# A change to a kernel

A Trainium2 kernel in raw Bass. Each change is traced through the code before it is run; then its result is given, and at the end why.

## The inputs

From the reference program:

~~~python
D_MODEL = 1024
BATCH = 1
SEQ = 1024
DEPTH = 1
N_META = 16
CHUNK = 128
Q_BLOCK = 128
PAD = CHUNK - N_META
D_SSD = 2 * D_MODEL
SSD_HEAD_DIM = 64
H_SSD = D_SSD // SSD_HEAD_DIM
SSD_GROUPS = 4
D_STATE = 128
CONV_K = 4
CONV_DIM = D_SSD + 2 * SSD_GROUPS * D_STATE
H_ATT = 16
ATT_HEAD_DIM = 64
D_ATT = H_ATT * ATT_HEAD_DIM
N_COLS = D_SSD + CONV_DIM + H_SSD + D_ATT + 3 * D_ATT + H_ATT + 2 * D_MODEL
EPS = 1e-6
PLE_DIM = 256
HEAD_DIM = 64
DIFF_HEADS = 4
DIFF_QK = 2 * HEAD_DIM
DIFF_V = 2 * HEAD_DIM
DIFF_WIDTH = DIFF_HEADS * DIFF_V
DIL_HEADS = 8
DIL_WIDTH = DIL_HEADS * HEAD_DIM
DIL_PATTERNS = ((128, 1), (512, 4), (2048, 16))
MIX_WIDTH = DIFF_WIDTH + DIL_WIDTH
NORM_EPS = 1e-6
MASK_VALUE = -1e30
IN_SPLIT_SIZES = (
    DIFF_HEADS * DIFF_QK,
    DIFF_HEADS * DIFF_QK,
    DIFF_WIDTH,
    DIL_WIDTH,
    DIL_WIDTH,
    DIL_WIDTH,
    MIX_WIDTH,
)
IN_WIDTH = sum(IN_SPLIT_SIZES)
_drawn_inputs = setup_inputs
def setup_inputs(seed=0):
    out = dict(first_inputs(seed))
    for name, value in second_inputs(seed + 1).items():
        if name != "x":
            out[name + "_2"] = value
    return out
def setup_inputs(seed=0):
    import zlib
    import numpy as np
    out = dict(_drawn_inputs(seed))
    spreads = {}
    factors = {'mix_norm_g_2': 6.635,
     'diff_q_norm_g_2': 8.0,
     'diff_k_norm_g_2': 8.0,
     'lambda_q1_2': 6.07,
     'lambda_k1_2': 4.399,
     'lambda_k2_2': 3.909,
     'diff_sub_norm_g_2': 8.0,
     'dil_q_norm_g_2': 8.0,
     'dil_k_norm_g_2': 8.0,
     'ple_norm_g_2': 8.0}
    for name, (base, spread) in spreads.items():
        noise = np.random.default_rng([zlib.crc32(name.encode()), seed]).standard_normal(out[name].shape)
        drawn = base * np.exp(spread * noise) if base else spread * noise
        out[name] = __import__('jax').numpy.asarray(drawn.astype(out[name].dtype))
    for name, factor in factors.items():
        out[name] = (out[name] * factor).astype(out[name].dtype)
    return out
~~~

## The kernel

This version passes the check below. Parts that the changes do not touch are left out, as marked.

~~~python
import concourse.bass as bass
from concourse import mybir
from contextlib import ExitStack
import math
F32 = mybir.dt.float32
F32R = mybir.dt.float32r
BF16 = mybir.dt.bfloat16
ALU = mybir.AluOpType
ACT = mybir.ActivationFunctionType
P = 128
D = 1024
T = 1024
META = 16
L = META + T
KT = D // P
CH = T // P
# ... lines 17 to 19 left out
EPS = 1e-6
NEG = -1e30
THIRDS = [(0, 348), (348, 696), (696, 1040)]
HALVES = [(META, META + 512), (META + 512, L)]
def chunk_cols(c):
    return (0, META) if c == 0 else (META + P * (c - 1), META + P * c)
USED = []
NUMBERS = 85
def semaphore(nc, ctx, name):
    USED.append(ctx.enter_context(nc.semaphore(name)))
    return USED[-1]
def clear_semaphores(nc):
    if len(USED) < NUMBERS:
        return
    with nc.Block() as block:
        @block.gpsimd
        def _(pool):
            for s in USED:
                pool.sem_clear(s)
    USED.clear()
class Chain:
    def __init__(self, eng, sem, per=0, i=0):
        self.eng, self.sem, self.per, self.i, self.n = eng, sem, per, i, 0
# ... lines 43 to 56 left out
        last = gemm_k(nc, out, w_hi, w_lo, a_hi(k), a_lo(k), k, kk)
# ... lines 58 to 61 left out
class Weights:
    def __init__(self, nc, ctx, src):
        self.nc, self.src, self.base = nc, src, -2
        self.raw = ctx.enter_context(nc.sbuf_tensor("w_raw", [P, 2, KT, P], F32))
        self.hi = ctx.enter_context(nc.sbuf_tensor("w_hi", [P, 2, KT, P], F32R))
        self.lo = ctx.enter_context(nc.sbuf_tensor("w_lo", [P, 2, KT, P], F32R))
        s = lambda n: ctx.enter_context(nc.semaphore("w_" + n))
# ... lines 69 to 71 left out
        self.turns = s("turns")
        self.ready = s("split")
        self.used = s("used")
    def credits(self, eng):
        eng.sem_inc(self.raw_free, 2)
        eng.sem_inc(self.used, 2)
    def load(self, eng, i, per, n):
        m = i * per + (self.base + n + 2)
        eng.wait_ge(self.raw_free, m + 1)
        src = self.src[bass.ds(m, 1)].rearrange("a p k -> (a p) k")
        eng.dma_start(self.raw[:, n % 2].rearrange("p k n -> p (k n)"), src).then_inc(self.loaded[n % 2], 16)
    def split(self, eng, i, per, n):
        m = i * per + (self.base + n + 2)
        r = n % 2
        eng.wait_ge(self.loaded[r], i * (8 * per) + 8 * (self.base + n - r + 2) + 16)
        eng.wait_ge(self.used, m + 1)
        eng.sem_inc(self.turns, 1)
        self.nc.gpsimd.tensor_scalar(self.hi[:, r], self.raw[:, r], 1.0, 1.0, ALU.mult, ALU.mult).then_inc(self.hi_done, 1)
        eng.wait_ge(self.hi_done, m + 1)
        self.nc.gpsimd.tensor_tensor(self.lo[:, r], self.raw[:, r], self.hi[:, r].bitcast(F32),
                                     ALU.subtract).then_inc(self.ready, 1)
        eng.wait_ge(self.ready, m + 1)
        eng.sem_inc(self.raw_free, 1)
    def wait(self, eng, i, per, n):
        eng.wait_ge(self.ready, i * per + (self.base + n + 1))
def norm_phase(nc, K, name, xT, cols, pieces, gain, u_hi, u_lo, keep=None):
    C = cols
    with ExitStack() as ctx:
        sq = ctx.enter_context(nc.sbuf_tensor(name + "_sq", [P, 2, C], F32))
        rs = ctx.enter_context(nc.sbuf_tensor(name + "_rs", [P, C], F32))
        rt = ctx.enter_context(nc.sbuf_tensor(name + "_rt", [P, C], F32))
        un = ctx.enter_context(nc.sbuf_tensor(name + "_un", [P, 2, C], F32))
        s = lambda n: semaphore(nc, ctx, name + n)
        squared, summed, rooted, inverted = s("_squared"), s("_summed"), s("_rooted"), s("_inverted")
        scaled, hi_ok, lo_pool, lo_dve = s("_scaled"), s("_hi"), s("_lo_pool"), s("_lo_dve")
        kept = s("_kept")
        block = ctx.enter_context(nc.Block())
        ps = K.psum
        def low(eng, ops, done, k):
            eng.wait_ge(hi_ok, k + 1)
            ops.tensor_tensor(u_lo[:, k], un[:, k % 2], u_hi[:, k].bitcast(F32), ALU.subtract).then_inc(done, 1)
        @block.sync
        def _(sp):
            if keep is not None:
                for k in range(KT):
                    sp.dma_start(keep[k], xT[:, k]).then_inc(kept, 16)
                sp.wait_ge(kept, 16 * KT)
        @block.scalar
        def _(act):
            for k in range(KT):
                if k >= 2:
                    act.wait_ge(summed, k - 1)
                nc.scalar.activation(sq[:, k % 2], xT[:, k], ACT.Square).then_inc(squared, 1)
            act.wait_ge(summed, KT)
            for j, (a, b) in enumerate(pieces):
                nc.scalar.activation(rt[:, a:b], ps[:, 512 * j:512 * j + b - a], ACT.Sqrt, scale=1.0 / D,
                                     bias=K.eps[:, 0:1]).then_inc(rooted, 1)
            for k in range(KT):
                act.wait_ge(scaled, k + 1)
                nc.scalar.activation(u_hi[:, k], un[:, k % 2], ACT.Copy).then_inc(hi_ok, 1)
        @block.tensor
        def _(pe):
            for k in range(KT):
                pe.wait_ge(squared, k + 1)
                for j, (a, b) in enumerate(pieces):
                    last = nc.tensor.matmul(ps[:, 512 * j:512 * j + b - a], K.ones[:, :], sq[:, k % 2, a:b],
                                            start=(k == 0), stop=(k == KT - 1))
                last.then_inc(summed, 1)
        @block.vector
        def _(dve):
            dve.wait_ge(rooted, len(pieces))
            nc.vector.reciprocal(rs[:, :], rt[:, :]).then_inc(inverted, 1)
            dve.wait_ge(inverted, 1)
            for k in range(KT):
                if k >= 2:
                    dve.wait_ge(lo_pool if k % 2 == 0 else lo_dve, k // 2)
                nc.vector.scalar_tensor_tensor(un[:, k % 2], xT[:, k], gain[:, k:k + 1], rs[:, :],
                                               ALU.mult, ALU.mult).then_inc(scaled, 1)
                if k >= 2 and k % 2 == 0:
                    low(dve, nc.vector, lo_dve, k - 1)
            low(dve, nc.vector, lo_dve, KT - 1)
        @block.gpsimd
# ... lines 154 to 216 stand in the diff
        sb = lambda n, sh, dt=F32: ctx.enter_context(nc.sbuf_tensor(n, sh, dt))
        wraw, whi, wlo = sb("wdf_raw", [P, KT, SM]), sb("wdf_hi", [P, KT, SM], F32R), sb("wdf_lo", [P, KT, SM], F32R)
        brow = sb("dtf_bias", [P, SM])
        arow = sb("a_row", [P, SSD_H])
        aneg = sb("a_neg", [P, SSD_H])
        sgn = sb("dtf_sign", [P, SM])
        names = ["raw", "v", "e", "w", "l", "q", "t", "z", "sp"]
        B = {n: sb("dtf_" + n, [P, NCH, SM]) for n in names}
        adt = sb("adt", [P, NCH, SSD_H])
        acs = sb("acs", [P, NCH, SSD_H])
        alast = sb("alast", [P, NCH, SSD_H])
        fT = sb("fT", [ATT_H, L])
        ncT = sb("ncT", [ATT_H, L])
        onesL = sb("onesL", [ATT_H, L])
        acT = sb("acs_rows", [SSD_H, T])
        eh, el = sb("nc_hi", [ATT_H, L], F32R), sb("nc_lo", [ATT_H, L], F32R)
        s = lambda n: semaphore(nc, ctx, n)
        w_in, w_split, proj, V, A, G, X, pemm, st, rows = (s("dtf_" + n) for n in
            ["loaded", "wsplit", "projected", "dve", "act", "pool", "x", "pe", "stored", "rows"])
        block = ctx.enter_context(nc.Block())
        ps = K.psum
        @block.sync
        def _(sp):
            K.W.credits(sp)
            sp.dma_start(wraw[:, :, :], K.d["wdf"]).then_inc(w_in, 16)
            sp.dma_start(brow[:, :], K.d["dtf_bias"].to_broadcast([P, SM])).then_inc(w_in, 16)
            sp.dma_start(arow[:, :], K.d["a_log"].to_broadcast([P, SSD_H])).then_inc(w_in, 16)
            for n in range(2):
                K.W.load(sp, 0, 0, n)
            sp.wait_ge(X, 1)
            sp.dma_start(K.s["nc"], ncT[:, :]).then_inc(st, 16)
            sp.wait_ge(X, 3)
            sp.dma_start(K.s["ech"][:, 0], eh[:, :].bitcast(F32)).then_inc(st, 16)
            sp.dma_start(K.s["ech"][:, 1], el[:, :].bitcast(F32)).then_inc(st, 16)
# ... lines 251 to 256 stand in the diff
            nc.gpsimd.tensor_copy(whi[:, :, :], wraw[:, :, :]).then_inc(G, 1)
            pool.wait_ge(G, 1)
            nc.gpsimd.tensor_tensor(wlo[:, :, :], wraw[:, :, :], whi[:, :, :].bitcast(F32), ALU.subtract).then_inc(w_split, 1)
            for n in range(2):
                K.W.split(pool, 0, 0, n)
        @block.tensor
        def _(pe):
            pe.wait_ge(w_split, 1)
            for c in range(NCH):
                a, b = chunk_cols(c)
                out = ps[0:b - a, SM * c:SM * (c + 1)]
                for k in range(KT):
                    nc.tensor.matmul(out, u_hi[:, k, a:b], whi[:, k], start=(k == 0), stop=False)
                    nc.tensor.matmul(out, u_hi[:, k, a:b], wlo[:, k], start=False, stop=False)
                    last = nc.tensor.matmul(out, u_lo[:, k, a:b], whi[:, k], start=False, stop=(k == KT - 1))
            last.then_inc(pemm, 1)
            pe.wait_ge(proj, 1)
            nc.tensor.matmul(ps[:, 512:768], K.tri[:, :], adt[:, 1:, :], start=True, stop=True)
            nc.tensor.matmul(ps[0:META, 768:800], K.tri[0:META, 0:META], adt[0:META, 0, :], start=True, stop=True)
            nc.tensor.matmul(ps[:, 1024:1280], K.ones[:, :], adt[:, 1:, :], start=True, stop=True)
            nc.tensor.matmul(ps[:, 1280:1312], K.ones[0:META, :], adt[0:META, 0, :], start=True, stop=True)
            for c in range(NCH):
                a, b = chunk_cols(c)
                last = nc.tensor.transpose(ps[0:ATT_H, 1536 + 512 * (c // 3) + P * (c % 3):1536 + 512 * (c // 3) + P * (c % 3) + b - a],
                                           B["sp"][0:b - a, c, SSD_H:SM], K.ident[0:b - a, 0:b - a])
            last.then_inc(pemm, 1)
            pe.wait_ge(V, 16)
            for c in range(1, NCH):
                last = nc.tensor.transpose(ps[0:SSD_H, 3072 + P * (c - 1):3072 + P * c], acs[:, c, :], K.ident[:, :])
            last.then_inc(pemm, 1)
        @block.scalar
        def _(act):
            act.wait_ge(w_in, 48)
            nc.scalar.activation(aneg[:, :], arow[:, :], ACT.Exp).then_inc(A, 1)
            act.wait_ge(V, 5)
            nc.scalar.activation(B["e"][:, :, :], B["e"][:, :, :], ACT.Exp, scale=-1.0).then_inc(A, 1)
            act.wait_ge(V, 6)
            nc.scalar.activation(B["l"][:, :, :], B["w"][:, :, :], ACT.Ln).then_inc(A, 1)
            act.wait_ge(V, 21)
            for g in range(GROUPS):
                nc.scalar.activation(sm[:, g, 3], sm[:, g, 3], ACT.Exp).then_inc(A, 1)
                nc.scalar.activation(sm[:, g, 4], alast[:, :, HG * g:HG * (g + 1)], ACT.Exp).then_inc(A, 1)
                nc.scalar.activation(sm[:, g, 5], acs[:, :, HG * g:HG * (g + 1)], ACT.Exp).then_inc(A, 1)
        @block.vector
        def _(dve):
# ... lines 302 to 331 left out
            tt(adt[:, :, :], B["sp"][:, :, 0:SSD_H], aneg[:, :].unsqueeze(1).to_broadcast([P, NCH, SSD_H]), ALU.mult).then_inc(proj, 1)
# ... lines 333 to 342 left out
            nc.vector.tensor_tensor_scan(ncT[:, :], onesL[:, :], fT[:, :], 0.0, ALU.mult, ALU.add).then_inc(X, 1)
# ... lines 344 to 346 left out
            nc.vector.scalar_tensor_tensor(el[:, :], ncT[:, :], -0.125, eh[:, :].bitcast(F32), ALU.mult, ALU.subtract).then_inc(X, 1)
# ... lines 348 to 351 left out
                nc.vector.tensor_copy(sm[:, g, 2], B["sp"][:, :, h])
# ... lines 353 to 356 left out
def ssd_phase(nc, K, u_hi, u_lo, sm):
    NCH, NP = CH + 1, 6 * 3
    with ExitStack() as ctx:
        sb = lambda n, sh, dt=F32: ctx.enter_context(nc.sbuf_tensor(n, sh, dt))
# ... lines 361 to 384 left out
        u_ok, sq_ok, norm_sum, rooted, yf_ok, stored = s("u"), s("sq"), s("normsum"), s("rooted"), s("yf"), s("stored")
        dchain = s("dve_chain")
        block = ctx.enter_context(nc.Block())
        ps = K.psum
        bank = lambda n, w=512: ps[:, 512 * n:512 * n + w]
        y_dst = K.s["y"].rearrange("(g f) p t -> g f p t", g=GROUPS)
        @block.sync
        def _(sp):
            sp.dma_start(par[:, :, :], K.d["conv_par"]).then_inc(par_in, 16)
            sp.sem_inc(stored, 16)
            with sp.Fori(0, GROUPS) as g:
                for n in range(10):
                    W.load(sp, g, 10, n)
            sp.wait_ge(stored, 64 * GROUPS + 16)
# ... lines 399 to 496 left out
        def _(act):
# ... lines 498 to 501 left out
            with act.Fori(0, GROUPS) as g:
# ... lines 503 to 537 left out
                for h in range(2):
                    nc.scalar.activation(rms[:, 512 * h:512 * (h + 1)], bank(2 + h), ACT.Sqrt, scale=1.0 / 512,
                                         bias=K.eps[:, 0:1]).then_inc(rooted, 1)
# ... lines 541 to 544 left out
        def _(dve):
# ... lines 546 to 548 left out
            with dve.Fori(0, GROUPS) as g:
# ... lines 550 to 627 left out
                for f in range(4):
                    dve.wait_ge(zsilu, g * 4 + f + 1)
                    tt(feats[:, f, META:L], feats[:, f, META:L], z[:, f], ALU.mult).then_inc(u_ok, 1)
                dve.wait_ge(rooted, g * 2 + 4)
                ch.link(nc.vector.reciprocal(rms[:, :], rms[:, :]))
                dve.wait_ge(sq_ok, g * 4 + 4)
                for f in range(4):
                    stt(feats[:, f, META:L], feats[:, f, META:L], cpg[:, 34 + f:35 + f], rms[:, :], ALU.mult, ALU.mult).then_inc(yf_ok, 1)
                dve.wait_ge(yf_ok, g * 4 + 4)
                assert ch.n == ch.per, ch.n
def ssd_out_phase(nc, K):
    NY = 16
    with ExitStack() as ctx:
        sb = lambda n, sh, dt=F32: ctx.enter_context(nc.sbuf_tensor(n, sh, dt))
# ... lines 642 to 645 left out
        s = lambda n: semaphore(nc, ctx, "so_" + n)
        y_in = [s(f"yin{q}") for q in range(4)]
        hi_ok, lo_ok, done, copied, stored = s("hi"), s("lo"), s("done"), s("copied"), [s("stored0"), s("stored1")]
        block = ctx.enter_context(nc.Block())
        ps = K.psum
# ... lines 651 to 653 left out
        def _(sp):
            with sp.Fori(0, 2) as h:
                for k in range(NY):
                    W.load(sp, h, NY, k)
            for r in range(2):
                sp.wait_ge(stored[r], 16 * 8)
        @block.gpsimd
        def _(pool):
            with pool.Fori(0, 2) as h:
                for n in range(NY):
                    W.split(pool, h, NY, n)
        @block.tensor
        def _(pe):
            with pe.Fori(0, 2) as h:
                for f in range(8):
                    pe.wait_ge(copied, h * 8 + f + 1)
                    for p in range(2):
                        W.wait(pe, h, NY, 2 * f + p)
                        for k in range(KT):
                            if f == 0:
                                pe.wait_ge(lo_ok, h * NY + 8 * p + k + 1)
# ... lines 675 to 678 left out
        def _(act):
            act.sem_inc(copied, 4)
            def fetch(h, q):
                if h == 1:
                    act.wait_ge(lo_ok, 4 * q + 4)
                act.dma_start(yraw[:, 4 * q:4 * q + 4], y_src[h, q]).then_inc(y_in[q], 16)
            def split(h, k):
                act.wait_ge(y_in[k // 4], 16 * h + 16)
                nc.scalar.activation(y_hi[:, k], yraw[:, k], ACT.Copy).then_inc(hi_ok, 1)
# ... lines 688 to 690 left out
            def finish(h, f):
# ... lines 692 to 694 left out
                nc.scalar.activation(res[:, f % 2], ps[:, 512 * (f % 4):512 * (f % 4 + 1)], ACT.Copy).then_inc(copied, 1)
                act.wait_ge(copied, h * 8 + f + 5)
# ... lines 697 to 714 left out
                finish(1, f)
        @block.vector
        def _(dve):
            for k in range(2 * NY):
                dve.wait_ge(hi_ok, k + 1)
                nc.vector.tensor_tensor(y_lo[:, k % NY], yraw[:, k % NY], y_hi[:, k % NY].bitcast(F32), ALU.subtract).then_inc(lo_ok, 1)
def pieces_of(n):
    return [(a, min(a + 512, n)) for a in range(0, n, 512)]
def run_passes(eng, n, one):
    with eng.Fori(0, n // 2 - 1) as i:
        one(i * 2, 0, True)
# ... lines 726 to 734 stand in the diff
    NU = len(units)
    first = lambda h, kb: max(512 * h, P * kb - META)
    rows = lambda h, kb: META if kb == 4 + 4 * h else P
    pieces = [[(0, 0, 144, 0), (1, 0, 272, 144)], [(2, 0, 400, 0), (3, 512, 528, 400)], [(3, 0, 512, 0)],
              [(4, 0, 512, 0)], [(4, 512, 656, 0), (5, 512, 784, 144), (7, 1024, 1040, 416)], [(5, 0, 512, 0)],
              [(6, 0, 512, 0)], [(6, 512, 912, 0)], [(7, 0, 512, 0)], [(7, 512, 1024, 0)]]
    NI, NM = len(pieces), len(pieces) + 2
    opens = {}
    for x in range(NI):
        for i, a, e, o in pieces[x]:
            opens.setdefault(i, (x, a))
# ... lines 746 to 748 left out
    NP, PRE = 13, 12
    cols = {Q0: HALVES[0], Q1: HALVES[1], K0: THIRDS[0], K1: THIRDS[1], K2: THIRDS[2], Z0: HALVES[0], Z1: HALVES[1],
            V0: THIRDS[0], V1: THIRDS[1], V2: THIRDS[2]}
# ... lines 752 to 763 left out
    with ExitStack() as ctx:
        sb = lambda n, sh, dt=F32: ctx.enter_context(nc.sbuf_tensor(n, sh, dt))
        W = K.W
        q_hi, q_lo = sb("f_qhi", [P, 2, T], F32R), sb("f_qlo", [P, 2, T], F32R)
        k_hi, k_lo = sb("f_khi", [P, 2, L], F32R), sb("f_klo", [P, 2, L], F32R)
        vT, zT = sb("f_vT", [P, L]), sb("f_zT", [P, T])
        V = sb("f_v", [P, CH + 1, 3, 64])
# ... lines 771 to 777 left out
        s = lambda n: semaphore(nc, ctx, "f_" + n)
# ... lines 779 to 785 left out
        block = ctx.enter_context(nc.Block())
        ps = K.psum
        ST, MX, OB, FB = 0, 1024, 2048, 3072
# ... lines 789 to 794 left out
        def _(sp):
            def lines(g, r):
                for j in range(2):
                    src = nc_src[g, j:j + 1] if isinstance(g, int) else nc_src[bass.ds(g, 1), j]
                    sp.dma_start(ncb[:, j], src.to_broadcast([P, L])).then_inc(nc_in, 16)
                for j in range(2):
                    src = row_src[g, j] if isinstance(g, int) else row_src[bass.ds(g, 1), j].rearrange("g a l -> (g a) l")
                    sp.dma_start(ek[64 * j + 1:64 * j + 3, r].bitcast(F32), src).then_inc(ek_in[r], 16)
# ... lines 803 to 822 left out
        def _(pool):
            with pool.Fori(0, PAIRS) as h:
                for n in range(4):
                    W.split(pool, h, 4, n)
# ... lines 827 to 833 left out
        def _(pe):
# ... lines 835 to 853 left out
            def turn_values(p, r, u, more=True):
                g = (G0, G1, G2).index(u)
                free_bank(p, u, more)
                bank = bank_of(place(r, u, more), 512)
# ... lines 858 to 861 left out
            def scores(p, r, x):
# ... lines 863 to 873 left out
                c0 = q0 - (P * kb - META)
# ... lines 875 to 973 left out
        def _(act):
            def empty(p, r, u, more=True):
                n = index(p, u, more)
                bank = lambda w: bank_of(place(r, u, more), w)
# ... lines 978 to 980 left out
                if u in (G0, G1, G2):
                    g = (G0, G1, G2).index(u)
                    act.wait_ge(pv_ok, p * NU + (NU + 9 if g == 0 else 13 if g == 1 else 14))
                    m, rs = (4, P) if g < 2 else (1, META)
                    src = bank(512)[0:rs, 0:P * m].rearrange("p (c t d) -> p c t d", c=m, t=2)
# ... lines 986 to 992 left out
                dst = {0: q_hi[:, 1 - r, a - META:b - META], 1: k_hi[:, 1 - r, a:b], 2: zT[:, a - META:b - META], 3: vT[:, a:b]}[tile[u]]
                nc.scalar.activation(dst, bank(b - a), ACT.Copy).then_inc(proj_act, 1)
            def exps(p, x):
# ... lines 996 to 999 left out
                src = ps[0:n, ST:ST + 1024].rearrange("p (j c) -> p j c", j=2)
# ... lines 1001 to 1012 left out
            def store(p, h):
                act.wait_ge(y_ok, p * 2 + h + 3)
                dst = y_dst[bass.ds(p, 1), :, 512 * h:512 * h + 512].rearrange("a p t -> (a p) t")
# ... lines 1016 to 1065 left out
        def _(dve):
            def low(p, r, u):
                a, b = cols[u]
                dve.wait_ge(proj_act, index(p, u) + 1)
                hi, lo = ((q_hi, q_lo) if tile[u] == 0 else (k_hi, k_lo))
                c = slice(a - META, b - META) if tile[u] == 0 else slice(a, b)
                nc.vector.tensor_tensor(lo[:, 1 - r, c], bank_of(place(r, u), b - a), hi[:, 1 - r, c].bitcast(F32), ALU.subtract).then_inc(proj_low, 1)
# ... lines 1073 to 1140 left out
def merge_phase(nc, K, u_hi, u_lo):
    with ExitStack() as ctx:
        sb = lambda n, sh, dt=F32: ctx.enter_context(nc.sbuf_tensor(n, sh, dt))
# ... lines 1144 to 1148 left out
        bias = sb("m_bias", [P, 2 * KT])
        s = lambda n: semaphore(nc, ctx, "m_" + n)
        y_in, hi_ok, lo_ok, p_in = [s("yin0"), s("yin1")], s("hi"), s("lo"), [s("pin0"), s("pin1")]
        b_in, unit, sig_ok, g1_ok, g2_ok, gm, m_ok = s("bin"), s("unit"), s("sig"), s("g1"), s("g2"), s("gm"), s("m")
        stored = [s("stored0"), s("stored1")]
        block = ctx.enter_context(nc.Block())
        ps = K.psum
# ... lines 1156 to 1162 left out
        def _(sp):
            sp.dma_start(bias[:, :], K.d["gate_bias"]).then_inc(b_in, 16)
            with sp.Fori(0, 4) as g:
                for n in range(6):
                    W.load(sp, g, 6, n)
        @block.gpsimd
        def _(pool):
            with pool.Fori(0, 4) as g:
                for n in range(6):
                    W.split(pool, g, 6, n)
# ... lines 1173 to 1247 left out
def linear_phase(nc, K, name, src, dst, add=False):
    with ExitStack() as ctx:
        sb = lambda n, sh, dt=F32: ctx.enter_context(nc.sbuf_tensor(name + n, sh, dt))
# ... lines 1251 to 1254 left out
        a_in, hi_ok, lo_ok, unit, copied = [s(f"_in{r}") for r in range(4)], s("_hi_ok"), s("_lo_ok"), s("_unit"), s("_copied")
        back_in = s("_back_in")
        block = ctx.enter_context(nc.Block())
        ps = K.psum
        @block.sync
        def _(sp):
            for k in range(2):
                W.load(sp, 0, 8, k)
            for k in range(KT):
                if k >= 4:
                    sp.wait_ge(lo_ok, k - 3)
                sp.dma_start(raw[:, k % 4], src[k]).then_inc(a_in[k % 4], 16)
            if add:
                sp.dma_start(dst[:, :, :], K.s["xT"].rearrange("k p t -> p k t")).then_inc(back_in, 16)
            for k in range(2, KT):
                W.load(sp, 0, 8, k)
        @block.gpsimd
        def _(pool):
            for n in range(KT):
                W.split(pool, 0, 8, n)
# ... lines 1275 to 1294 left out
        def _(act):
            for k in range(KT):
                act.wait_ge(a_in[k % 4], 16 * (k // 4 + 1))
                nc.scalar.activation(a_hi[:, k], raw[:, k % 4], ACT.Copy).then_inc(hi_ok, 1)
            for u in range(2 * KT):
                act.wait_ge(unit, u + 1)
                if u % 2 == 1:
                    act.sem_inc(W.used, 1)
                if add:
                    continue
                nc.scalar.activation(dst[:, u // 2, 512 * (u % 2):512 * (u % 2 + 1)], ps[:, 512 * (u % 8):512 * (u % 8 + 1)],
                                     ACT.Copy).then_inc(copied, 1)
        @block.vector
        def _(dve):
            for k in range(KT):
                dve.wait_ge(hi_ok, k + 1)
                nc.vector.tensor_tensor(a_lo[:, k], raw[:, k % 4], a_hi[:, k].bitcast(F32), ALU.subtract).then_inc(lo_ok, 1)
            if add:
                dve.wait_ge(back_in, 16)
                for u in range(2 * KT):
                    dve.wait_ge(unit, u + 1)
                    at = dst[:, u // 2, 512 * (u % 2):512 * (u % 2 + 1)]
                    nc.vector.tensor_tensor(at, at, ps[:, 512 * (u % 8):512 * (u % 8 + 1)], ALU.add).then_inc(copied, 1)
def residual_phase(nc, K, o, gain, xr):
    with ExitStack() as ctx:
        sb = lambda n, sh, dt=F32: ctx.enter_context(nc.sbuf_tensor(n, sh, dt))
        sq, rs = sb("r_sq", [P, 2, T]), sb("r_rs", [P, T])
        s = lambda n: semaphore(nc, ctx, "r_" + n)
        x_in, squared, summed, rooted, inv, scaled, added = (s(n) for n in ["xin", "squared", "summed", "rooted", "inv", "scaled", "added"])
        added_pool = s("added_pool")
        POOL = 4
        block = ctx.enter_context(nc.Block())
        ps = K.psum
        @block.sync
        def _(sp):
            sp.dma_start(xr[:, :, :], K.s["xT"].rearrange("k p t -> p k t")).then_inc(x_in, 16)
        @block.scalar
        def _(act):
            for k in range(KT):
                if k >= 2:
                    act.wait_ge(summed, k - 1)
                nc.scalar.activation(sq[:, k % 2], o[:, k], ACT.Square).then_inc(squared, 1)
            act.wait_ge(summed, KT)
            for h in range(2):
                nc.scalar.activation(rs[:, 512 * h:512 * (h + 1)], ps[:, 512 * h:512 * (h + 1)], ACT.Sqrt, scale=1.0 / D,
                                     bias=K.eps[:, 0:1]).then_inc(rooted, 1)
        @block.tensor
        def _(pe):
            for k in range(KT):
                pe.wait_ge(squared, k + 1)
                for h in range(2):
                    last = nc.tensor.matmul(ps[:, 512 * h:512 * (h + 1)], K.ones[:, :], sq[:, k % 2, 512 * h:512 * (h + 1)],
                                            start=(k == 0), stop=(k == KT - 1))
                last.then_inc(summed, 1)
        @block.vector
        def _(dve):
            dve.wait_ge(rooted, 2)
            nc.vector.reciprocal(rs[:, :], rs[:, :]).then_inc(inv, 1)
            dve.wait_ge(inv, 1)
            for k in range(KT):
                nc.vector.scalar_tensor_tensor(o[:, k], o[:, k], gain[:, k:k + 1], rs[:, :], ALU.mult, ALU.mult).then_inc(scaled, 1)
            dve.wait_ge(x_in, 16)
            for k in range(POOL, KT):
                dve.wait_ge(scaled, k + 1)
                nc.vector.tensor_tensor(xr[:, k], xr[:, k], o[:, k], ALU.add).then_inc(added, 1)
        @block.gpsimd
        def _(pool):
            pool.wait_ge(x_in, 16)
            for k in range(POOL):
                pool.wait_ge(scaled, k + 1)
                nc.gpsimd.tensor_tensor(xr[:, k], xr[:, k], o[:, k], ALU.add).then_inc(added_pool, 1)
def mixers_phase(nc, K, u_hi, u_lo):
    PASSES, DIFF, U, SPAN = 8, 4, 16, 2 * T - P
# ... lines 1368 to 1404 left out
    with ExitStack() as ctx:
        sb = lambda n, sh, dt=F32: ctx.enter_context(nc.sbuf_tensor("a_" + n, sh, dt))
# ... lines 1407 to 1409 left out
        V = sb("v", [P, CH, 4, 64])
# ... lines 1411 to 1413 left out
        S = sb("biased", [P, 2, T])
        sq, un = sb("sq", [P, 2, 512]), sb("un", [P, 2, 512])
# ... lines 1416 to 1423 left out
        sq_ok, rs_ok, rs_c, un_ok, hi_ok, lo_ok = s("squared"), s("rs"), s("rs_chain"), s("scaled"), s("hi"), s("lo")
# ... lines 1425 to 1430 left out
        block = ctx.enter_context(nc.Block())
        ps = K.psum
        ST, MX, OB, GB = 0, 1024, 2048, 3072
# ... lines 1434 to 1438 left out
        ms = lambda it: vT[:, (it[2] if it[0] == "S" else 1 - it[2]) % 2]
        halves = sb("minus_half_eps", [P, 1])
        y2 = lambda it: sq[:, 1] if it[0] == "N" else vT[:, 0] if it[2] == GQ1 else den[:, :]
        strip_at = lambda i, c: T - P - P * i + c
        def least(eng, sem, n):
            if n > 0:
                eng.wait_ge(sem, n)
        @block.sync
        def _(sp):
            sp.dma_start(par[:, 0], K.d["par_diff"]).then_inc(par_in, 16)
            sp.dma_start(par[:, 1], K.d["par_dil"]).then_inc(par_in, 16)
            def load_strips(q):
                least(sp, add_ok, 16 * (q - 1))
                for j in range(1 if diff(q) else 2):
                    src = K.d["strips"][q if diff(q) else DIFF + 2 * (q - DIFF) + j]
# ... lines 1454 to 1479 left out
        def _(pool):
            def split_rows(q, g):
                c = 4 * q + g
                if g in (GK0, GK1):
                    at = slice(512 * g, 512 * g + 512)
                    hi, lo = k_hi[:, q % 2, at], k_lo[:, q % 2, at]
                    least(pool, st_ok, 16 * (q - 1))
                else:
                    n = 2 * q + g - GQ0
                    hi, lo = q_hi[:, n % 3], q_lo[:, n % 3]
# ... lines 1490 to 1504 left out
        def _(pe):
# ... lines 1506 to 1516 left out
            def extra(it, done):
# ... lines 1518 to 1521 left out
                bank = small(it)
# ... lines 1523 to 1590 left out
            for p in range(-1, PASSES):
                q = p + 1
                for x in range(U):
                    X = nexts(p, x)
# ... lines 1595 to 1619 left out
        def _(act):
# ... lines 1621 to 1641 left out
            def serve(it):
# ... lines 1643 to 1654 left out
                if kind == "T":
                    least(act, pv_ok, 16 * (q - 1) + (12 if g == 0 else 16))
                    src = small(it).rearrange("p (c t d) -> p c t d", c=4, t=2)
# ... lines 1658 to 1680 left out
            def row_sums(q, i):
                act.wait_ge(neg_ok, 8 * q + i + 1)
                for j in range(2):
                    nc.scalar.activation(S[:, j], S[:, j], ACT.Exp, bias=nm[:, q % 2, i, j:j + 1],
                                         accum_out=ls[:, q % 2, i, j:j + 1]).then_inc(qexp_ok, 1)
# ... lines 1686 to 1713 left out
            for p in range(-1, PASSES):
                q = p + 1
                for x in range(U):
                    X = nexts(p, x)
# ... lines 1718 to 1746 left out
        def _(dve):
            tt, stt = nc.vector.tensor_tensor, nc.vector.scalar_tensor_tensor
            def add(X):
# ... lines 1750 to 1755 left out
            def scale(q, g):
# ... lines 1757 to 1759 left out
                gain = par[:, 0 if diff(q) else 1, t:t + 1]
# ... lines 1761 to 1793 left out
            def lse_rows(q, h):
# ... lines 1795 to 1801 left out
                rows, high = lse[:, :].rearrange("p (i j) -> p i j", j=2), lseh[:, :].rearrange("p (i j) -> p i j", j=2)
# ... lines 1803 to 1843 left out
            for p in range(-1, PASSES):
                q = p + 1
                for x in range(U):
                    X = nexts(p, x)
# ... lines 1848 to 1877 left out
        sb = lambda n, sh: ctx.enter_context(nc.sbuf_tensor("lam_" + n, sh, F32))
# ... lines 1879 to 1881 left out
        block = ctx.enter_context(nc.Block())
        @block.sync
        def _(sp):
            sp.dma_start(v[:, :, :].rearrange("p a b -> p (a b)"), K.d["lambdas"].to_broadcast([P, 256])).then_inc(v_in, 16)
            sp.dma_start(par[:, :], K.d["par_diff"]).then_inc(v_in, 16)
        @block.scalar
        def _(act):
            act.wait_ge(V, 2)
            nc.scalar.activation(e[:, :], e[:, :], ACT.Exp).then_inc(A, 1)
        @block.vector
        def _(dve):
            ch = Chain(dve, V)
            dve.wait_ge(v_in, 32)
            vv = v[:, :, :].rearrange("p (a b) n -> p a b n", b=2)
            ch.link(nc.vector.tensor_tensor(pr[:, :, :], vv[:, :, 0], vv[:, :, 1], ALU.mult))
            ch.link(nc.vector.reduce_sum(e[:, :], pr[:, :, :], axis=mybir.AxisListType.X))
            dve.wait_ge(A, 1)
            ch.link(nc.vector.tensor_tensor(K.neglam[:, :], e[:, 1:2], e[:, 0:1], ALU.subtract))
            ch.link(nc.vector.tensor_scalar(K.neglam[:, :], K.neglam[:, :], -LAM0, None, ALU.add))
            ch.link(nc.vector.tensor_scalar(K.outgain[:, :], par[:, 2:3], 1.0 - LAM0, None, ALU.mult))
def final_phase(nc, K, u_hi, u_lo, xr):
    with ExitStack() as ctx:
        sb = lambda n, sh, dt=F32: ctx.enter_context(nc.sbuf_tensor("g_" + n, sh, dt))
# ... lines 1905 to 1913 left out
        gate_mm, ple_mm, sig_ok, prod_ok, sum_ok, turned, copied = (s(n) for n in
            ["gate_mm", "ple_mm", "sig", "prod", "sum", "turned", "copied"])
        stored = [s("stored0"), s("stored1")]
        block = ctx.enter_context(nc.Block())
        ps = K.psum
# ... lines 1919 to 1927 left out
        def _(sp):
            sp.dma_start(p_in[:, :, :], K.d["p"][0, 0].rearrange("(c p) n -> p c n", p=P)).then_inc(in_p, 16)
            sp.dma_start(pw[:, :, :], K.d["w_ple"].rearrange("f p k -> p f k")).then_inc(in_w, 16)
            for n in range(KT - 2):
                W.load(sp, 0, 8, n)
            for f in range(KT):
                sp.wait_ge(copied, 2 * f + 2)
                sp.dma_start(out[f], ot[:, f % 2]).then_inc(stored[f % 2], 16)
            for r in range(2):
                sp.wait_ge(stored[r], 64)
        @block.gpsimd
        def _(pool):
            pool.wait_ge(in_w, 16)
            w4 = pw[:, :, :].rearrange("p f (k n) -> p f k n", k=2)
            nc.gpsimd.tensor_copy(pw_hi[:, :, :, :], w4).then_inc(w_hi_ok, 1)
            pool.wait_ge(w_hi_ok, 1)
            nc.gpsimd.tensor_tensor(pw_lo[:, :, :, :].rearrange("p f k n -> p (f k n)"), pw[:, :, :].rearrange("p f k -> p (f k)"),
                                    pw_hi[:, :, :, :].rearrange("p f k n -> p (f k n)").bitcast(F32), ALU.subtract).then_inc(w_lo_ok, 1)
            for n in range(KT - 2):
                W.split(pool, 0, 8, n)
        @block.tensor
        def _(pe):
# ... lines 1950 to 1957 left out
            def turn(f):
                pe.wait_ge(sum_ok, f + 1)
                for h in range(2):
                    if f >= 1:
                        pe.wait_ge(copied, 2 * f + h - 1)
# ... lines 1963 to 1965 left out
                    last.then_inc(turned, 1)
            for f in range(KT):
                W.wait(pe, 0, 8, f)
                for h in range(2):
# ... lines 1970 to 1972 left out
                    gemm(nc, ps[:, c], W.hi[:, f % 2], W.lo[:, f % 2], lambda k: u_hi[:, k, c], lambda k: u_lo[:, k, c]).then_inc(gate_mm, 1)
# ... lines 1974 to 1986 left out
        def _(act):
            for g in range(2):
                act.wait_ge(pturn, 4 * g + 4)
                for k in range(2):
                    nc.scalar.activation(pT[:, k, 512 * g:512 * (g + 1)], ps[:, 3072 + 512 * k:3072 + 512 * (k + 1)], ACT.Copy).then_inc(p_ok, 1)
            act.wait_ge(p_ok, 4)
            nc.scalar.activation(p_hi[:, :, :], pT[:, :, :], ACT.Copy).then_inc(p_hi_ok, 1)
# ... lines 1994 to 2005 left out
        def _(dve):
            dve.wait_ge(p_hi_ok, 1)
            nc.vector.tensor_tensor(p_lo[:, :, :], pT[:, :, :], p_hi[:, :, :].bitcast(F32), ALU.subtract).then_inc(p_lo_ok, 1)
            for f in range(KT):
                dve.wait_ge(ple_mm, 2 * f + 2)
                dve.wait_ge(sig_ok, 2 * f + 2)
                nc.vector.tensor_tensor(gate[:, :], gate[:, :], ps[:, 1024:2048], ALU.mult).then_inc(prod_ok, 1)
                dve.wait_ge(prod_ok, f + 1)
                nc.vector.tensor_tensor(xr[:, f], xr[:, f], gate[:, :], ALU.add).then_inc(sum_ok, 1)
def program(nc, d, s):
    K = Kernel(d, s)
    with ExitStack() as top:
        sb = lambda n, sh, dt=F32: top.enter_context(nc.sbuf_tensor(n, sh, dt))
        K.psum = top.enter_context(nc.psum_tensor("psum", [P, 4096], F32))
        K.ident, K.tri, K.ones = sb("ident", [P, P]), sb("tri", [P, P]), sb("ones", [P, P])
        K.eps = sb("eps", [P, 1])
        K.pairs = sb("pairs", [P, P])
# ... lines 2023 to 2042 stand in the diff
            K.W.base = 10 * GROUPS
            ssd_out_phase(nc, K)
            clear_semaphores(nc)
            K.W.base = K.W.base + 32
            fox_phase(nc, K, u_hi, u_lo)
            clear_semaphores(nc)
            K.W.base = K.W.base + 4 * KT
            merge_phase(nc, K, u_hi, u_lo)
            clear_semaphores(nc)
        with ExitStack() as two:
            sb2 = lambda n, sh, dt=F32: two.enter_context(nc.sbuf_tensor(n, sh, dt))
            with ExitStack() as c2:
                h_hi, h_lo = (c2.enter_context(nc.sbuf_tensor("h_" + n, [P, KT, T], F32R)) for n in ("hi", "lo"))
                with ExitStack() as c1:
                    o = c1.enter_context(nc.sbuf_tensor("w_out_o", [P, KT, T], F32))
                    K.W.base = K.W.base + 3 * KT
                    linear_phase(nc, K, "l1", K.s["merged"], o)
                    clear_semaphores(nc)
                    xr = c1.enter_context(nc.sbuf_tensor("x_res", [P, KT, T], F32))
                    residual_phase(nc, K, o, K.gains[:, KT:2 * KT], xr)
                    clear_semaphores(nc)
                    lambda_phase(nc, K)
                    clear_semaphores(nc)
                    norm_phase(nc, K, "n2", xr, T, [(0, 512), (512, 1024)], K.gains[:, 2 * KT:3 * KT], h_hi, h_lo, keep=K.s["xT"])
                    clear_semaphores(nc)
                K.W.base = K.W.base + KT
                mixers_phase(nc, K, h_hi, h_lo)
                clear_semaphores(nc)
            K.W.base = K.W.base + 32
            xr = sb2("x_res2", [P, KT, T])
            linear_phase(nc, K, "l2", K.s["mix"], xr, add=True)
            clear_semaphores(nc)
            with ExitStack() as c4:
                r_hi, r_lo = (c4.enter_context(nc.sbuf_tensor("r_" + n, [P, KT, T], F32R)) for n in ("hi", "lo"))
                norm_phase(nc, K, "n3", xr, T, [(0, 512), (512, 1024)], K.gains[:, 3 * KT:4 * KT], r_hi, r_lo)
                clear_semaphores(nc)
                K.W.base = K.W.base + KT
                final_phase(nc, K, r_hi, r_lo, xr)
                clear_semaphores(nc)
# ... lines 2082 to 2086 left out
def kernel(**inputs):
# ... lines 2088 to 2091 left out
    I = {k: np.asarray(v) for k, v in inputs.items()}
    g = lambda n: I[n][0]
    A = {}
# ... lines 2095 to 2112 left out
    halves = np.stack([np.eye(P, dtype=np.float32), later.T, later]).reshape(3, 2, 64, P).transpose(2, 0, 1, 3).reshape(64, 6 * P)
# ... lines 2114 to 2150 left out
    s["xT"] = nc.dram_tensor("s_xT", (KT, P, T), F32, kind="Internal").ap()
# ... lines 2152 to 2160 left out
~~~

## The check

Each version is built for the chip and then run in the instruction-level simulator with its race detector on. The run must end, and the outputs must be finite and agree with the reference within bounds. A version can fail by a data race, a semaphore race, a deadlock, NaN or inf, wrong values, a read of memory that it has not written, or a refusal by the build. The simulator fills memory that was never written with NaN and refuses most reads of bytes that still belong to an earlier tile.

## Change 1, to the kernel above

~~~diff
--- before.py
+++ after.py
@@ -154,63 +154,112 @@
         def _(pool):
             for k in range(0, KT, 2):
                 low(pool, nc.gpsimd, lo_pool, k)
-def load_phase(nc, K, xT):
+def least(eng, sem, n):
+    if not isinstance(n, int) or n > 0:
+        eng.wait_ge(sem, n)
+def lead_phase(nc, K, xT, gain, u_hi, u_lo):
+    NCH = CH + 1
     with ExitStack() as ctx:
-        xt = ctx.enter_context(nc.sbuf_tensor("x_tok", [P, CH + 1, D], F32))
-        s = lambda n: semaphore(nc, ctx, n)
-        const_in, out_xT = s("const_in"), s("xT_stored")
-        x_in = [s(f"x_in{c}") for c in range(CH + 1)]
-        turned, copied = s("x_turned"), s("x_copied")
-        ms = s("eps_set")
+        sb = lambda n, sh, dt=F32: ctx.enter_context(nc.sbuf_tensor("x_" + n, sh, dt))
+        xt = sb("tok", [P, NCH, D])
+        squares, un = sb("squares", [P, D]), sb("un", [P, 2, KT, P])
+        total, rs, diag = sb("total", [P, NCH]), sb("rs", [P, NCH]), sb("diag", [P, 2, P])
+        s = lambda n: semaphore(nc, ctx, "x_" + n)
+        const_in, late_in, set_ok = s("const_in"), s("late_in"), s("set")
+        x_in = [s(f"in{c}") for c in range(NCH)]
+        turned, copied, squared, rooted, inverted, diag_ok, spread, scaled, hi_ok, lo_ok = (s(n) for n in
+            ["turned", "copied", "squared", "rooted", "inverted", "diag", "spread", "scaled", "hi", "lo"])
         block = ctx.enter_context(nc.Block())
         ps = K.psum
-        halves = ctx.enter_context(nc.sbuf_tensor("halves_f32", [P, 6 * P], F32))
-        consts = [(halves, K.d["halves"]), (K.ident, K.d["ident"]), (K.tri, K.d["tri"]), (K.gains, K.d["gains"]), (K.pairs, K.d["pairs"])]
+        halves = sb("halves", [P, 6 * P])
+        consts = [(K.ident, K.d["ident"]), (K.gains, K.d["gains"]), (halves, K.d["halves"]), (K.tri, K.d["tri"]), (K.pairs, K.d["pairs"])]
+        size = lambda c: META if c == 0 else P
+        turns = lambda c: ps[:, 1024 * (c % 2):1024 * (c % 2) + 1024].rearrange("p (k n) -> p k n", k=KT)[:, :, 0:size(c)]
+        rows = lambda c: ps[:, 2048 + 512 * (c % 2):2048 + 512 * (c % 2) + size(c)]
+        cols_of = lambda c: slice(*chunk_cols(c))
         @block.sync
         def _(sp):
-            for dst, src in consts:
-                sp.dma_start(dst[:, :], src).then_inc(const_in, 16)
-            for c in range(CH + 1):
-                n = META if c == 0 else P
-                src = K.d["meta"] if c == 0 else K.d["x"][0, P * (c - 1):P * c, :]
-                sp.dma_start(xt[0:n, c, :], src).then_inc(x_in[c], 16)
+            for c in range(2):
+                sp.dma_start(xt[0:size(c), c, :], K.d["x"][0, P * (c - 1):P * c, :] if c else K.d["meta"]).then_inc(x_in[c], 16)
+                sp.dma_start(consts[c][0][:, :], consts[c][1]).then_inc(const_in, 16)
+            for c in range(2, NCH):
+                sp.dma_start(xt[:, c, :], K.d["x"][0, P * (c - 1):P * c, :]).then_inc(x_in[c], 16)
+            for dst, src in consts[2:]:
+                sp.dma_start(dst[:, :], src).then_inc(late_in, 16)
+            sp.wait_ge(copied, NCH)
             for k in range(KT):
-                sp.wait_ge(copied, 2 * (CH + 1))
-                sp.dma_start(K.s["xT"][k], xT[:, k, META:L]).then_inc(out_xT, 16)
-            sp.wait_ge(out_xT, 16 * KT)
+                sp.dma_start(K.s["xT"][k], xT[:, k, META:L]).then_inc(K.kept, 16)
+        @block.tensor
+        def _(pe):
+            def spread_rows(c):
+                n = size(c)
+                pe.wait_ge(diag_ok, c + 1)
+                least(pe, scaled, c - 1)
+                nc.tensor.matmul(rows(c), K.ones[0:n, :], diag[0:n, c % 2, 0:n], start=True, stop=True).then_inc(spread, 1)
+            pe.wait_ge(const_in, 32)
+            pe.wait_ge(set_ok, 1)
+            for c in range(NCH):
+                n = size(c)
+                pe.wait_ge(x_in[c], 16)
+                if c >= 2:
+                    pe.wait_ge(copied, c - 1)
+                for k in range(KT):
+                    last = nc.tensor.transpose(turns(c)[:, k], xt[0:n, c, P * k:P * (k + 1)], K.ident[0:n, 0:n])
+                last.then_inc(turned, 1)
+                if c >= 1:
+                    spread_rows(c - 1)
+            spread_rows(NCH - 1)
+        @block.scalar
+        def _(act):
+            def high(c):
+                act.wait_ge(scaled, c + 1)
+                nc.scalar.activation(u_hi[:, :, cols_of(c)], un[:, c % 2, :, 0:size(c)], ACT.Copy).then_inc(hi_ok, 1)
+            act.wait_ge(set_ok, 1)
+            for c in range(NCH):
+                n = size(c)
+                act.wait_ge(x_in[c], 16)
+                least(act, squared, c)
+                nc.scalar.activation(squares[0:n, :], xt[0:n, c, :], ACT.Square, accum_out=total[0:n, c:c + 1]).then_inc(squared, 1)
+                act.wait_ge(squared, c + 1)
+                nc.scalar.activation(total[0:n, c:c + 1], total[0:n, c:c + 1], ACT.Sqrt, scale=1.0 / D, bias=K.eps[0:n, 0:1]).then_inc(rooted, 1)
+                act.wait_ge(turned, c + 1)
+                nc.scalar.activation(xT[:, :, cols_of(c)], turns(c), ACT.Copy).then_inc(copied, 1)
+                if c >= 1:
+                    high(c - 1)
+            high(NCH - 1)
         @block.vector
         def _(dve):
-            dve.wait_ge(const_in, 16 * len(consts))
+            def low(c):
+                dve.wait_ge(hi_ok, c + 1)
+                nc.vector.tensor_tensor(u_lo[:, :, cols_of(c)], un[:, c % 2, :, 0:size(c)], u_hi[:, :, cols_of(c)].bitcast(F32),
+                                        ALU.subtract).then_inc(lo_ok, 1)
+            nc.vector.memset(K.eps[:, :], EPS)
+            nc.vector.memset(K.ones[:, :], 1.0).then_inc(set_ok, 1)
+            dve.wait_ge(const_in, 32)
+            for c in range(NCH):
+                n = size(c)
+                dve.wait_ge(rooted, c + 1)
+                nc.vector.reciprocal(rs[0:n, c:c + 1], total[0:n, c:c + 1]).then_inc(inverted, 1)
+                dve.wait_ge(inverted, c + 1)
+                least(dve, spread, c - 1)
+                nc.vector.tensor_scalar(diag[0:n, c % 2, 0:n], K.ident[0:n, 0:n], rs[0:n, c:c + 1], None, ALU.mult).then_inc(diag_ok, 1)
+                if c >= 2:
+                    low(c - 2)
+                dve.wait_ge(spread, c + 1)
+                dve.wait_ge(copied, c + 1)
+                least(dve, lo_ok, c - 1)
+                for k in range(KT):
+                    last = nc.vector.scalar_tensor_tensor(un[:, c % 2, k, 0:n], xT[:, k, cols_of(c)], gain[:, k:k + 1], rows(c), ALU.mult, ALU.mult)
+                last.then_inc(scaled, 1)
+            low(NCH - 2)
+            low(NCH - 1)
+        @block.gpsimd
+        def _(pool):
+            pool.wait_ge(late_in, 16 * len(consts[2:]))
             hv = halves[:, :].rearrange("p (n a c) -> p n a c", n=3, a=2)
-            nc.vector.tensor_copy(K.halfid[:, :, :], hv[:, 0])
-            nc.vector.tensor_scalar(K.maskq[:, :, :], hv[:, 1], NEG, None, ALU.mult)
-            nc.vector.tensor_scalar(K.maskk[:, :, :], hv[:, 2], NEG, None, ALU.mult)
-            nc.vector.memset(K.eps[:, :], EPS)
-            nc.vector.memset(K.ones[:, :], 1.0).then_inc(ms, 1)
-            dve.wait_ge(ms, 1)
-        @block.tensor
-        def _(pe):
-            pe.wait_ge(const_in, 16 * len(consts))
-            for c in range(CH + 1):
-                n = META if c == 0 else P
-                pe.wait_ge(x_in[c], 16)
-                for h in range(2):
-                    u = 2 * c + h
-                    if u >= 4:
-                        pe.wait_ge(copied, u - 3)
-                    for f in range(4):
-                        last = nc.tensor.transpose(ps[:, 512 * (u % 4) + P * f:512 * (u % 4) + P * f + n],
-                                                   xt[0:n, c, P * (4 * h + f):P * (4 * h + f + 1)], K.ident[0:n, 0:n])
-                    last.then_inc(turned, 1)
-        @block.scalar
-        def _(act):
-            for c in range(CH + 1):
-                a, b = chunk_cols(c)
-                for h in range(2):
-                    u = 2 * c + h
-                    act.wait_ge(turned, u + 1)
-                    bank = ps[:, 512 * (u % 4):512 * (u % 4) + 512].rearrange("p (f n) -> p f n", f=4)
-                    nc.scalar.activation(xT[:, 4 * h:4 * h + 4, a:b], bank[:, :, 0:b - a], ACT.Copy).then_inc(copied, 1)
+            nc.gpsimd.tensor_copy(K.halfid[:, :, :], hv[:, 0])
+            nc.gpsimd.tensor_scalar(K.maskq[:, :, :], hv[:, 1], NEG, 0.0, ALU.mult, ALU.add)
+            nc.gpsimd.tensor_scalar(K.maskk[:, :, :], hv[:, 2], NEG, 0.0, ALU.mult, ALU.add)
 def small_phase(nc, K, u_hi, u_lo, sm):
     NCH = CH + 1
     with ExitStack() as ctx:
@@ -251,6 +300,7 @@
             sp.wait_ge(rows, 1)
             sp.dma_start(K.s["acs"], acT[:, :]).then_inc(st, 16)
             sp.wait_ge(st, 64)
+            sp.wait_ge(K.kept, 16 * KT)
         @block.gpsimd
         def _(pool):
             pool.wait_ge(w_in, 48)
@@ -726,9 +776,6 @@
         one(i * 2 + 1, 1, True)
     one(n - 2, 0, True)
     one(n - 1, 1, False)
-def least(eng, sem, n):
-    if not isinstance(n, int) or n > 0:
-        eng.wait_ge(sem, n)
 def fox_phase(nc, K, u_hi, u_lo):
     PAIRS = ATT_H // 2
     units = [(0, kb) for kb in range(5)] + [(1, kb) for kb in range(9)]
@@ -2023,20 +2070,19 @@
         K.neglam, K.outgain = sb("neglam", [P, 1]), sb("outgain", [P, 1])
         K.gains = sb("gains", [P, 4 * KT])
         K.W = Weights(nc, top, K.d["w_all"])
+        K.kept = top.enter_context(nc.semaphore("xT_kept"))
         with ExitStack() as one:
             sb1 = lambda n, sh, dt=F32: one.enter_context(nc.sbuf_tensor(n, sh, dt))
             K.halfid, K.maskq, K.maskk = (sb1(n, [P, 2, P], BF16) for n in ("halfid", "maskq", "maskk"))
             u_hi, u_lo = sb1("u_hi", [P, KT, L], F32R), sb1("u_lo", [P, KT, L], F32R)
             with ExitStack() as c0:
-                xT = c0.enter_context(nc.sbuf_tensor("xT", [P, KT, L], F32))
-                load_phase(nc, K, xT)
-                clear_semaphores(nc)
-                norm_phase(nc, K, "n0", xT, L, THIRDS, K.gains[:, 0:KT], u_hi, u_lo)
-                clear_semaphores(nc)
-            with ExitStack() as c0:
                 sm = c0.enter_context(nc.sbuf_tensor("ssd_small", [P, GROUPS, 6, CH + 1, HG], F32))
-                small_phase(nc, K, u_hi, u_lo, sm)
-                clear_semaphores(nc)
+                with ExitStack() as c1:
+                    xT = c1.enter_context(nc.sbuf_tensor("xT", [P, KT, L], F32))
+                    lead_phase(nc, K, xT, K.gains[:, 0:KT], u_hi, u_lo)
+                    clear_semaphores(nc)
+                    small_phase(nc, K, u_hi, u_lo, sm)
+                    clear_semaphores(nc)
                 K.W.base = 0
                 ssd_phase(nc, K, u_hi, u_lo, sm)
                 clear_semaphores(nc)
~~~

### Trace

1. Hunks in order.
 - `load_phase` gives way to `lead_phase`, and `least` moves up in the file. New SBUF: `tok`, `squares`, `un`, `total`, `rs`, `diag`, `halves`. PSUM: `turns` on banks 0-3, `rows` on banks 4-5. Semaphores: 3 + 9 + 10 = 22.
 - `small_phase`: SP gains `sp.wait_ge(K.kept, 16 * KT)`.
 - Near `fox_phase`: the later `least` is deleted.
 - `program`: adds `K.kept`; `sm` is allocated before `xT`; `xT` lives through `small_phase`; the `n0` norm call goes.

2. Loads. SP issues meta, ident, x chunk 0, gains, chunks 2..8, then halves, tri and pairs. `const_in` reaches 32 only when ident and gains have both landed. `late_in` reaches 48 for the last three. PE and ACT each wait `x_in[c]` at 16, one DMA per semaphore. PE and DVE wait `const_in` 32, and Pool waits `late_in` 48. Every load therefore has a waiter, and no wait relies on a partial count of a shared semaphore.

3. Who writes `K.eps` and `K.ones` before their first reads? DVE runs two memsets, and only the second carries `set_ok`. ACT waits `set_ok` 1 before the Sqrt that reads eps; PE waits it before using ones. The eps memset has no increment of its own. The Trainium skill says VectorE's queue is strict FIFO and describes a pipeline flush between DVE ops; its warning concerns a DVE op reading the previous op's result with no semaphore. Here the reader is another engine, behind the later op's completion. A small doubt remains for a detector that wants one increment per write; the eight `un` writes under one `scaled` have the same form.

4. ACT statistics. At c=0, Square covers 16 rows of `xt` and `accum_out` writes `total[0:16, 0:1]`; `squared` becomes 1. ACT waits 1, then takes the root in place; `rooted` becomes 1. At c=1, `least(act, squared, 1)` orders reuse of `squares`. At c=8 the full 128 rows go to column 8. The value is sqrt(sum/1024 + eps), the old formula. DVE waits `rooted` c+1, inverts, and waits `inverted` c+1 before using `rs` as a pointer scalar, which respects the stale-scalar warning.

5. Does the spread matmul give the right layout? `diag[i, j]` is ident times `rs[i]`. With lhsT `K.ones[0:n, :]` of shape [n, 128] and rhs [n, n], the output is [128, n] with `rs[j]` in column j. At c=0, n=16 on both sides, so no unwritten part of `diag` is read. `scalar_tensor_tensor` then forms xT * gain * rs with one PSUM tensor input, legal for VectorE.

6. PSUM transposes. `turns(0)` is columns 0..1023, `turns(1)` 1024..2047. Each transpose fills one 128-column slot, entirely inside one bank. Chunk 0 writes 16 columns per slot, and ACT reads `[:, :, 0:16]`, so nothing unwritten is read. At c=2, PE waits `copied` 1, the evacuation of chunk 0; at c=8 it waits 7, chunk 6. PE therefore never writes a bank pair that ACT is reading.

7. PSUM rows. Chunk c uses bank 4 + c%2. `least(pe, scaled, c - 1)` at c=2 waits 1, so DVE has finished with bank 4; at c=8 it waits 7, meaning chunk 6 is done. DVE waits `spread` c+1 before reading. Banks 4 and 5 are separate from `turns`, and ACT never touches them.

8. SBUF double buffers. `diag[c%2]` is rewritten after `spread >= c-1`; at c=2 that means matmul 0 has completed. `un[c%2]` is rewritten after `lo_ok >= c-1`; at c=2, `low(0)` is done, and it waited `hi_ok` 1, so ACT's read is done too. At c=8, `lo_ok` 7 covers `low(6)`. In the tail, `low(7)` and `low(8)` make nine, and every `u_lo` column is filled.

9. Can the four engines lock up? DVE at c waits on `spread_rows(c)`, which PE issues after the transposes of c+1. Those need `copied` c, meaning chunk c-1. ACT gives `copied` for c-1 before `high(c-2)`, and that needs only DVE trip c-2.
 - c=1: PE transposes chunk 1 with no `copied` wait, then spreads row 0 on `diag_ok` 1; DVE finishes trip 0 after `copied` 1; ACT's `high(0)` proceeds.
 - c=5: DVE's `low(3)` needs `hi_ok` 4, which ACT issues in its trip 4, after `scaled` 4.
 - c=8: the final `spread_rows(8)` needs `diag_ok` 9, which needs `low(5)` but not `high(8)`.
 The order is acyclic.

10. Storing `xT`. SP waits `copied` 9, the last ACT write, then issues eight DMAs counting 128 on `K.kept`. They may still be running when `lead_phase` ends. `xT` stays allocated through `small_phase`, whose SP waits 128 before its block ends. Is the count cleared in between? `K.kept` comes from `nc.semaphore`, not the recording helper, so it is not in `USED`. The DRAM copy is next read in `residual_phase`, well after that wait.

11. Pool constants. `tensor_copy` and two-scalar `tensor_scalar` on SBUF follow the form in `split`. `hv[:, 1]` is [P, 2, 128], matching `maskq`. Adding 0.0 changes no mask value beyond the sign of zero. Nothing in this block or `small_phase` as printed reads the masks. The unsignalled tail rests on the block boundary, as does the last `lo_pool` increment in `norm_phase`.

12. Space. During `small_phase`: u_hi, u_lo and xT take 99840 B, the weights 24576, `sm` 6912, and its own buffers about 48 KiB, near 180,500 B plus a few KiB of constants. `lead_phase` has about 53 KiB of its own beside the same 131 kB, near 185,000 B. Both lie clear of 208 KiB.

13. Semaphore bookkeeping. The early total falls from 14 + 9 to 22, and one permanent semaphore is added. `clear_semaphores` may therefore fire one phase later. Some phases' counts are in left-out lines, so the exact point cannot be formed; nothing printed shows an exhaustion.

14. Names: `least` is defined before use, and `mixers_phase` keeps its own. `THIRDS` and `K.gains` still exist for their other users.

15. Weighing. No printed line yields a fault. The riskiest access is the store of `xT` that outlives its block, closed by the `K.kept` wait in `small_phase`; next is the single increment after several DVE writes, then the shifted clearing point. The forecast is that the version passes.

Verdict before the run: it passes the check (chance of passing: 83 in 100).

### Result

The version passed the check. It also gave the right result on a Trainium2 chip.

## Why change 1 passed

A near version failed with a semaphore race:

~~~text
SemaphoreRace: DVE (I-280) waits for semaphore $108 x_const_in >= 32, which can be met by SP (I-53) (incremented it to 16), SP (I-55) (incremented it to 32) and also by SP (I-55) (incremented it to 32), SP (I-63) (incremented it to 48): on hardware the wait may pass after either.
~~~

From that version to this one:

~~~diff
--- before.py
+++ after.py
@@ -166,5 +166,5 @@
         total, rs, diag = sb("total", [P, NCH]), sb("rs", [P, NCH]), sb("diag", [P, 2, P])
         s = lambda n: semaphore(nc, ctx, "x_" + n)
-        const_in, set_ok = s("const_in"), s("set")
+        const_in, late_in, set_ok = s("const_in"), s("late_in"), s("set")
         x_in = [s(f"in{c}") for c in range(NCH)]
         turned, copied, squared, rooted, inverted, diag_ok, spread, scaled, hi_ok, lo_ok = (s(n) for n in
@@ -186,5 +186,5 @@
                 sp.dma_start(xt[:, c, :], K.d["x"][0, P * (c - 1):P * c, :]).then_inc(x_in[c], 16)
             for dst, src in consts[2:]:
-                sp.dma_start(dst[:, :], src).then_inc(const_in, 16)
+                sp.dma_start(dst[:, :], src).then_inc(late_in, 16)
             sp.wait_ge(copied, NCH)
             for k in range(KT):
@@ -256,5 +256,5 @@
         @block.gpsimd
         def _(pool):
-            pool.wait_ge(const_in, 16 * len(consts))
+            pool.wait_ge(late_in, 16 * len(consts[2:]))
             hv = halves[:, :].rearrange("p (n a c) -> p n a c", n=3, a=2)
             nc.gpsimd.tensor_copy(K.halfid[:, :, :], hv[:, 0])
~~~

The place most easily broken is the wait for the early constants. `dve.wait_ge(const_in, 32)`, like PE's, must mean that ident and gains have both landed. SP issues them first, then chunks 2 to 8, then halves, tri and pairs. Here the last three increment `late_in`, so `const_in` gets exactly two increments of 16 and 32 is its full count. Pool waits `late_in` at 48, which is again all three.

In the near version all five DMAs raised `const_in`, to 80. The message says that DVE's wait for 32 can be met by I-53 and I-55, or by I-55 and I-63. By issue order these are likely ident, gains and halves: seven chunk loads lie between I-55 and I-63. The wait could thus pass with ident not landed.

The message states the race. The Trainium skill gives the rule behind it: DMA completion is not FIFO per issuing engine, and DMAs in flight that share a semaphore can fill a count before an earlier one has landed. Issue order on SP therefore did not protect the near version. In the replaced `load_phase` one shared `const_in` was sound because DVE and PE waited for `16 * len(consts)`, the full count.

The trace in hindsight. The forecast was right. Step 2 decided it: `const_in` reaches 32 only with ident and gains, `late_in` takes the other three, so no wait rests on "a partial count of a shared semaphore". Step 15 ranks other accesses as riskiest and passes over this one.

Step 11 is false in a detail: "`tensor_copy` and two-scalar `tensor_scalar` on SBUF follow the form in `split`". `split` issues `tensor_scalar` and `tensor_tensor`; the printed Pool `tensor_copy` precedents are `whi` in `small_phase` and `pw_hi` in `final_phase`. Step 12 also slips in a unit: the buffers of `lead_phase` come to 53,320 B, about 52 KiB and not 53, which leaves its total near 185,000 B and its conclusion standing.

The pass settles, for the checker, the doubt of step 3 (one increment after several DVE writes) and the clearing point of step 13, which rested on left-out lines. The chip run gave the right result too.

To carry over. When a change makes a consumer wait for only the first few DMAs of a group, check that no later DMA increments the same semaphore, unless it is ordered after that wait or after the increments that the wait counts: the waited value must be the full count of everything on it that is not so ordered.
